# Last feed-forward block: regrouping of hidden tiles between the plain products and the seven-product block scheme, with the matching weight plan and down projection

A Trainium2 kernel in Tile, reviewed for correctness before it was run.

## The reference

~~~python
import math
import jax, jax.numpy as jnp
from jax import lax
import numpy as np
D_MODEL = 1024
BATCH = 1
SEQ = 512
DEPTH = 2
N_MIXERS = 2
N_A_LAYERS = (DEPTH + 1) // 2
N_B_LAYERS = DEPTH // 2
DA_HEADS = 8
DA_HEAD_DIM = 64
DA_V_DIM = 2 * DA_HEAD_DIM
Q_BLOCK = 128
REL_BUCKETS = 32
REL_MAX_EXACT = REL_BUCKETS // 2
REL_MAX_DIST = 128
SGU_CHUNK = 128
SGU_WIDTH = D_MODEL
SGU_GROUPS = 8
SGU_GROUP_DIM = SGU_WIDTH // SGU_GROUPS
D_FF = 2816
N_MOD = 9
EPS = 1e-6
NEG_INF = -1e30
kernel_name = 'hybrid_diffattn_sgu_macaron'
def rms_norm(x, g):
    x32 = x.astype(jnp.float32)
    y = x32 * lax.rsqrt(jnp.mean(x32 * x32, axis=-1, keepdims=True) + EPS)
    return (y * g.astype(jnp.float32)).astype(x.dtype)
def layer_norm(x, g, b):
    x32 = x.astype(jnp.float32)
    mu = jnp.mean(x32, axis=-1, keepdims=True)
    xc = x32 - mu
    y = xc * lax.rsqrt(jnp.mean(xc * xc, axis=-1, keepdims=True) + EPS)
    return (y * g.astype(jnp.float32) + b.astype(jnp.float32)).astype(x.dtype)
def modulate(h, shift, scale):
    return h * (1.0 + scale[:, None, :]) + shift[:, None, :]
def swiglu(h, wg, wu, wd):
    return (jax.nn.silu(h @ wg) * (h @ wu)) @ wd
def t5_bucket(rel):
    n = jnp.maximum(rel, 0)
    nf = jnp.maximum(n, 1).astype(jnp.float32)
    large = REL_MAX_EXACT + (jnp.log(nf / REL_MAX_EXACT) / math.log(REL_MAX_DIST / REL_MAX_EXACT)
                             * (REL_BUCKETS - REL_MAX_EXACT)).astype(jnp.int32)
    large = jnp.minimum(large, REL_BUCKETS - 1)
    return jnp.where(n < REL_MAX_EXACT, n, large)
def diff_attention(h, w_qkv, q_g, k_g, lq1, lk1, lq2, lk2, subln_g, w_o, rel_bias, lambda_init):
    B, S, _ = h.shape
    q, k, v = jnp.split(h @ w_qkv, 3, axis=-1)
    q = rms_norm(q.reshape(B, S, DA_HEADS, 2, DA_HEAD_DIM), q_g)
    k = rms_norm(k.reshape(B, S, DA_HEADS, 2, DA_HEAD_DIM), k_g)
    v32 = v.reshape(B, S, DA_HEADS, DA_V_DIM).astype(jnp.float32)
    k32 = k.astype(jnp.float32)
    f32 = jnp.float32
    lam = (jnp.exp(jnp.sum(lq1.astype(f32) * lk1.astype(f32)))
           - jnp.exp(jnp.sum(lq2.astype(f32) * lk2.astype(f32))) + lambda_init)
    scale = 1.0 / math.sqrt(DA_HEAD_DIM)
    nb = S // Q_BLOCK
    qb = q.reshape(B, nb, Q_BLOCK, DA_HEADS, 2, DA_HEAD_DIM).transpose(1, 0, 2, 3, 4, 5)
    k_pos = jnp.arange(S, dtype=jnp.int32)
    table = rel_bias.astype(f32)
    def block(args):
        q_blk, bi = args
        q_pos = bi * Q_BLOCK + jnp.arange(Q_BLOCK, dtype=jnp.int32)
        rel = q_pos[:, None] - k_pos[None, :]
        bias = jnp.where((rel >= 0)[..., None], table[t5_bucket(rel)], NEG_INF)
        bias = bias.transpose(2, 0, 1)
        logits = jnp.einsum('bqhcd,bkhcd->bhcqk', q_blk.astype(f32), k32) * scale + bias[None, :, None]
        p = jax.nn.softmax(logits, axis=-1)
        attn = p[:, :, 0] - lam * p[:, :, 1]
        o = jnp.einsum('bhqk,bkhe->bqhe', attn, v32)
        o = rms_norm(o, subln_g) * (1.0 - lambda_init)
        return o.reshape(B, Q_BLOCK, DA_HEADS * DA_V_DIM).astype(h.dtype)
    out = lax.map(block, (qb, jnp.arange(nb, dtype=jnp.int32)))
    out = out.transpose(1, 0, 2, 3).reshape(B, S, DA_HEADS * DA_V_DIM)
    return out @ w_o
def spatial_gating(h, w_in, ln_g, ln_b, w_s, b_s, w_out):
    B, S, _ = h.shape
    z = jax.nn.gelu(h @ w_in, approximate=False)
    u, v = jnp.split(z, 2, axis=-1)
    v = layer_norm(v, ln_g, ln_b)
    nc = S // SGU_CHUNK
    v = v.reshape(B, nc, SGU_CHUNK, SGU_GROUPS, SGU_GROUP_DIM)
    causal = jnp.tril(jnp.ones((SGU_CHUNK, SGU_CHUNK), dtype=w_s.dtype))
    mixed = jnp.einsum('gts,bnsgc->bntgc', w_s * causal, v) + b_s.T[:, :, None]
    gated = u * mixed.reshape(B, S, SGU_WIDTH)
    return gated @ w_out
def _normal(k, shape, std):
    return jax.random.normal(k, shape, jnp.float32) * std
def setup_inputs(seed: int = 0) -> dict:
    key = jax.random.key(seed)
    ks = jax.random.split(key, 32)
    D, F = D_MODEL, D_FF
    gain = lambda k, shape: 1.0 + _normal(k, shape, 0.1)
    return {
        'x': _normal(ks[0], (BATCH, SEQ, D), 1.0),
        'c': _normal(ks[1], (BATCH, D), 1.0),
        'rel_bias': _normal(ks[2], (REL_BUCKETS, DA_HEADS), 0.5),
        'ada_w': _normal(ks[3], (DEPTH, D, N_MOD * D), 0.5 * D ** -0.5),
        'ada_b': _normal(ks[4], (DEPTH, N_MOD * D), 0.02),
        'ln_ffn1': gain(ks[5], (DEPTH, D)),
        'ffn1_wg': _normal(ks[6], (DEPTH, D, F), D ** -0.5),
        'ffn1_wu': _normal(ks[7], (DEPTH, D, F), D ** -0.5),
        'ffn1_wd': _normal(ks[8], (DEPTH, F, D), F ** -0.5),
        'ln_mix': gain(ks[9], (DEPTH, D)),
        'ln_ffn2': gain(ks[10], (DEPTH, D)),
        'ffn2_wg': _normal(ks[11], (DEPTH, D, F), D ** -0.5),
        'ffn2_wu': _normal(ks[12], (DEPTH, D, F), D ** -0.5),
        'ffn2_wd': _normal(ks[13], (DEPTH, F, D), F ** -0.5),
        'ln_out': gain(ks[14], (DEPTH, D)),
        'attn_w_qkv': _normal(ks[15], (N_A_LAYERS, D, 3 * D), D ** -0.5),
        'attn_q_norm': gain(ks[16], (N_A_LAYERS, DA_HEAD_DIM)),
        'attn_k_norm': gain(ks[17], (N_A_LAYERS, DA_HEAD_DIM)),
        'attn_lq1': _normal(ks[18], (N_A_LAYERS, DA_HEAD_DIM), 0.1),
        'attn_lk1': _normal(ks[19], (N_A_LAYERS, DA_HEAD_DIM), 0.1),
        'attn_lq2': _normal(ks[20], (N_A_LAYERS, DA_HEAD_DIM), 0.1),
        'attn_lk2': _normal(ks[21], (N_A_LAYERS, DA_HEAD_DIM), 0.1),
        'attn_subln': gain(ks[22], (N_A_LAYERS, DA_V_DIM)),
        'attn_w_o': _normal(ks[23], (N_A_LAYERS, D, D), D ** -0.5),
        'sgu_w_in': _normal(ks[24], (N_B_LAYERS, D, 2 * SGU_WIDTH), D ** -0.5),
        'sgu_ln_g': gain(ks[25], (N_B_LAYERS, SGU_WIDTH)),
        'sgu_ln_b': _normal(ks[26], (N_B_LAYERS, SGU_WIDTH), 0.02),
        'sgu_w_s': _normal(ks[27], (N_B_LAYERS, SGU_GROUPS, SGU_CHUNK, SGU_CHUNK), SGU_CHUNK ** -0.5),
        'sgu_b_s': gain(ks[28], (N_B_LAYERS, SGU_GROUPS, SGU_CHUNK)),
        'sgu_w_out': _normal(ks[29], (N_B_LAYERS, SGU_WIDTH, D), SGU_WIDTH ** -0.5),
    }
def reference(x, c, rel_bias, ada_w, ada_b, ln_ffn1, ffn1_wg, ffn1_wu, ffn1_wd, ln_mix,
              ln_ffn2, ffn2_wg, ffn2_wu, ffn2_wd, ln_out, attn_w_qkv, attn_q_norm, attn_k_norm,
              attn_lq1, attn_lk1, attn_lq2, attn_lk2, attn_subln, attn_w_o, sgu_w_in, sgu_ln_g,
              sgu_ln_b, sgu_w_s, sgu_b_s, sgu_w_out):
    c_act = jax.nn.silu(c)
    for i in range(DEPTH):
        mod = c_act @ ada_w[i] + ada_b[i]
        sh1, sc1, g1, sh2, sc2, g2, sh3, sc3, g3 = jnp.split(mod, N_MOD, axis=-1)
        h = modulate(rms_norm(x, ln_ffn1[i]), sh1, sc1)
        x = x + 0.5 * g1[:, None, :] * swiglu(h, ffn1_wg[i], ffn1_wu[i], ffn1_wd[i])
        h = modulate(rms_norm(x, ln_mix[i]), sh2, sc2)
        j = i // N_MIXERS
        if i % N_MIXERS == 0:
            lambda_init = 0.8 - 0.6 * math.exp(-0.3 * i)
            mix = diff_attention(h, attn_w_qkv[j], attn_q_norm[j], attn_k_norm[j], attn_lq1[j],
                                 attn_lk1[j], attn_lq2[j], attn_lk2[j], attn_subln[j], attn_w_o[j],
                                 rel_bias, lambda_init)
        else:
            mix = spatial_gating(h, sgu_w_in[j], sgu_ln_g[j], sgu_ln_b[j], sgu_w_s[j], sgu_b_s[j],
                                 sgu_w_out[j])
        x = x + g2[:, None, :] * mix
        h = modulate(rms_norm(x, ln_ffn2[i]), sh3, sc3)
        x = x + 0.5 * g3[:, None, :] * swiglu(h, ffn2_wg[i], ffn2_wu[i], ffn2_wd[i])
        x = rms_norm(x, ln_out[i])
    return x
_drawn_inputs = setup_inputs
def setup_inputs(seed=0):
    import zlib
    import numpy as np
    out = dict(_drawn_inputs(seed))
    spreads = {}
    factors = {'ln_ffn2': 2.696,
     'attn_q_norm': 4.105,
     'attn_k_norm': 4.92,
     'attn_lq2': 8.0,
     'attn_lk2': 6.542,
     'attn_subln': 2.725,
     'sgu_ln_g': 3.618,
     'sgu_ln_b': 8.0}
    for name, (base, spread) in spreads.items():
        noise = np.random.default_rng([zlib.crc32(name.encode()), seed]).standard_normal(out[name].shape)
        drawn = base * np.exp(spread * noise) if base else spread * noise
        out[name] = __import__('jax').numpy.asarray(drawn.astype(out[name].dtype))
    for name, factor in factors.items():
        out[name] = (out[name] * factor).astype(out[name].dtype)
    return out
~~~

## The kernel before

This version passed the check below.

Parts that the change does not touch are left out, as marked.

~~~python
import math
from contextlib import ExitStack
import numpy as np
import concourse.bass as bass
import concourse.tile as tile
from concourse import mybir
from concourse.masks import make_identity, make_lower_triangular
from concourse._compat import with_exitstack
F32 = mybir.dt.float32
F32R = mybir.dt.float32r
U32 = mybir.dt.uint32
I32 = mybir.dt.int32
AF = mybir.ActivationFunctionType
ALU = mybir.AluOpType
AX = mybir.AxisListType
P = 128
S = 512
D = 1024
KT = D // P
FF = 2816
FT = FF // P
H = 8
HD = 64
NB = S // P
EPS = 1e-6
NEG = -1e30
BUCKETS = 32
MAX_EXACT = 16
MAX_DIST = 128
NCOL = 640
# ... lines 31 to 53 left out
def macaron_kernel(ctx: ExitStack, tc: tile.TileContext, T: dict, out: bass.AP):
    nc = tc.nc
    V, A, PE, G, SY = (InOrder(tc, e) for e in (nc.vector, nc.scalar, nc.tensor, nc.gpsimd, nc.sync))
# ... lines 57 to 59 left out
    cst = ctx.enter_context(tc.tile_pool(name="cst", bufs=1))
    tiny = ctx.enter_context(tc.tile_pool(name="tiny", bufs=4))
    hxp = ctx.enter_context(tc.tile_pool(name="hxp", bufs=1))
    wrp = ctx.enter_context(tc.tile_pool(name="wrp", bufs=4))
    whp = ctx.enter_context(tc.tile_pool(name="whp", bufs=5))
    apool = ctx.enter_context(tc.tile_pool(name="apool", bufs=24))
    npool = ctx.enter_context(tc.tile_pool(name="npool", bufs=2))
    accp = ctx.enter_context(tc.tile_pool(name="accp", bufs=1))
    psm = ctx.enter_context(tc.tile_pool(name="psm", bufs=6, space=bass.MemoryType.PSUM))
    pss = ctx.enter_context(tc.tile_pool(name="pss", bufs=2, space=bass.MemoryType.PSUM))
    dram = ctx.enter_context(tc.tile_pool(name="dram", bufs=1, space=bass.MemoryType.DRAM))
# ... lines 71 to 74 left out
    def mm_bank():
        return psm.tile([P, 512], F32, tag="mm", name=nm("mm"))
    def sm_bank():
        return pss.tile([P, 512], F32, tag="sm", name=nm("sm"))
    def a_tile(dt=F32):
        return apool.tile([P, S], dt, tag="a", name=nm("a"))
# ... lines 81 to 89 left out
    def rsqrt(v, n):
        if n <= 4:
            y = tiny.tile([P, 32], F32, tag="rq_y", name=nm("rq_y"))
            G.tensor_tensor(out=y[:, :n], in0=v, in1=mhalf[:, :n], op=ALU.pow)
            return y[:, :n]
        i = tiny.tile([P, 32], U32, tag="rq_i", name=nm("rq_i"), bufs=2)
        j = tiny.tile([P, 32], I32, tag="rq_j", name=nm("rq_j"), bufs=2)
# ... lines 97 to 99 left out
        for it in range(3):
            t = tiny.tile([P, 32], F32, tag="rq_t", name=nm("rq_t"), bufs=2)
            tt(t[:, :n], y, y, ALU.mult)
            u = tiny.tile([P, 32], F32, tag="rq_u", name=nm("rq_u"), bufs=2)
            stt(u[:, :n], t[:, :n], -0.5, v, ALU.mult, ALU.mult)
            z = tiny.tile([P, 32], F32, tag="rq_y", name=nm("rq_y"))
# ... lines 106 to 108 left out
    ident = cst.tile([P, P], F32, name="ident")
    make_identity(nc, ident)
    mhalf = cst.tile([P, 32], F32, name="mhalf")
    V.memset(mhalf, -0.5)
    ones = cst.tile([P, 1], F32, name="ones")
    V.memset(ones, 1.0)
    warm = tiny.tile([P, 1], F32, tag="warm", name="warm")
# ... lines 116 to 118 left out
    ones_r = cst.tile([P, P], F32R, name="ones_r")
    V.tensor_copy(out=ones_r, in_=ones_f)
    x = [hxp.tile([P, S], F32, name=f"x{d}") for d in range(KT)]
    h_hi = [hxp.tile([P, S], F32R, name=f"hh{d}") for d in range(KT)]
    h_lo = [hxp.tile([P, S], F32R, name=f"hl{d}") for d in range(KT)]
    ada_w, ada_b = T["ada_w"], T["ada_b"]
    plan = []
    def add_w(key, parts, k, n):
        plan.append(dict(key=key, parts=parts, k=k, n=n, kind="w"))
    def wsrc(w, r0, k, c0, n):
        return w[r0 : r0 + k * P, c0 : c0 + n].rearrange("(k p) c -> p k c", p=P)
    class Stream:
# ... lines 131 to 136 left out
        def load(self, i):
# ... lines 138 to 144 left out
            r = wrp.tile([P, 1024], F32, tag="wr", name=nm("wr"))
# ... lines 146 to 150 left out
        def conv(self, i):
# ... lines 152 to 161 left out
            hi = whp.tile([P, 1024], F32R, tag="wh", name=nm("wh"))
            lo = whp.tile([P, 1024], F32R, tag="wl", name=nm("wl"))
# ... lines 164 to 167 left out
            )
        def get(self, key):
            pos = next(i for i, it in enumerate(plan) if it["key"] == key)
            while self.nload < min(len(plan), pos + 1 + self.ahead):
# ... lines 172 to 179 left out
    BLOCKS = ("A", "C+D", "C+D-A", "B", "A-C", "B+A-C-D", "D")
    fast_pool = [None]
    def raw_block(name):
        if name in "AB":
            return wrp.tile([P, 1024], F32, tag="wr", name=nm("wr"))
        return fast_pool[0].tile([P, 1024], F32, tag="wq", name=nm("wq"), bufs=3)
    def sum_block(it):
        raw, name = it["raw"], it["name"]
        if name == "C+D":
            raw["S"] = fast_pool[0].tile([P, 1024], F32, tag="ws", name=nm("ws"), bufs=1)
            tt(raw["S"], raw["C"], raw["D"], ALU.add)
            r = raw["S"]
        elif name == "C+D-A":
            r = raw["S"]
            tt(r, r, raw["A"], ALU.subtract)
        elif name == "A-C":
            r = raw["A"]
            tt(r, r, raw.pop("C"), ALU.subtract)
        elif name == "B+A-C-D":
            r = raw["B"]
            tt(r, r, raw.pop("S"), ALU.subtract)
        else:
            r = raw[name]
        hi = whp.tile([P, 1024], F32R, tag="wh", name=nm("wh"))
        lo = whp.tile([P, 1024], F32R, tag="wl", name=nm("wl"))
        A.copy(out=hi, in_=r)
        tt(lo, r, hi.bitcast(F32), ALU.subtract)
        if name in ("A-C", "B+A-C-D", "D"):
            del raw[{"A-C": "A", "B+A-C-D": "B", "D": "D"}[name]]
        return tuple(z.rearrange("p (k c) -> p k c", k=4) for z in (hi, lo))
    mod = {}
    acc_of = {}
    def finish_mod(l, m, ps):
        o = cst.tile([P, KT], F32, name=f"mod{l}_{m}")
# ... lines 214 to 216 left out
        elif m % 3 == 1:
            t = tiny.tile([P, KT], F32, tag="modt", name=nm("modt"))
# ... lines 219 to 226 left out
    def ada_step(key, w):
        _, l, m, j = key
        if j == 0:
            acc_of[(l, m)] = accp.tile([P, D], F32, tag="acc", name=nm("acc"))
# ... lines 231 to 235 left out
        if j == KT - 1:
            for q in range(2):
                split_of[(l, m, q)] = split(a[:, q * S : (q + 1) * S])
            late.append([1, l, m])
    late, split_of = [], {}
    def flush_late(force=False):
        for it in list(late):
            if pend:
                return
            it[0] -= 1
            if it[0] <= 0 or force:
                late.remove(it)
                _, l, m = it
                col = tiny.tile([P, KT], F32, tag="mcol", name=nm("mcol"))
                for q in range(2):
                    hi, lo = split_of.pop((l, m, q))
                    ps = sm_bank()
                    PE.matmul(ps, lhsT=ones_r, rhs=hi, start=True, stop=False)
                    PE.matmul(ps, lhsT=ones_r, rhs=lo, start=False, stop=True)
                    for d in range(4):
                        jk = tiny.tile([P, P], F32, tag="junk", name=nm("junk"), bufs=1)
# ... lines 257 to 266 left out
    }
    def groups_of(first):
        if first:
            h1 = [[0, 1, 2]] + [[f, f + 1] for f in range(3, 11, 2)] + [[11]]
            h2 = [[f, f + 1] for f in range(12, 22, 2)]
        else:
            h1 = [[f, f + 1] for f in range(0, 12, 2)]
            h2 = [[f, f + 1] for f in range(12, 22, 2)]
        return h1, h2
    def kchunks(n):
        return [(k, min(4, n - k)) for k in range(0, n, 4)]
    def add_k(key, w, r0, nk, c0, n):
        for k0, kn in kchunks(nk):
            add_w(key + (k0,), [(0, n, wsrc(w, r0 + k0 * P, kn, c0, n))], kn, n)
    def get_k(key, nk):
        for k0, kn in kchunks(nk):
            hi, lo = st.get(key + (k0,))
            yield k0, kn, hi, lo
    def plan_down(tag, w, r0, n, final=False):
        pairs = range(2) if final and n > 4 else range(4)
        for pr in pairs:
            add_k((tag, pr), w, r0, n, pr * 256, 256)
        if final and n > 4:
            for k0 in range(0, n, 2):
                add_w((tag, "f", k0), [(0, 512, wsrc(w, r0 + k0 * P, 2, 512, 512))], 2, 512)
    FAST = ((1, 2),)
    def fast_parts():
        return [[0, 1]] + [list(range(f, f + 4)) for f in range(2, FT, 4)]
    def plan_fast(l, b):
        wg, wu, wd = ffn_w[(l, b)]
        parts = fast_parts()
        for n, fts in enumerate(parts):
            f0, nf = fts[0], len(fts)
            for m, w in (("g", wg), ("u", wu)):
                if nf == 2:
                    add_k((m, l, b, f0), w, 0, KT, f0 * P, 2 * P)
                    continue
                raw = {}
                block = lambda i, j: wsrc(w, 4 * j * P, 4, (f0 + 2 * i) * P, 2 * P)
                loads = {"A": [("A", block(0, 0))], "C+D": [("C", block(1, 0)), ("D", block(1, 1))],
                         "B": [("B", block(0, 1))]}
                for name in BLOCKS:
                    plan.append(dict(key=("s", m, l, b, f0, name), kind="s", name=name, raw=raw,
                                     parts=loads.get(name, ())))
            plan_down(("d", l, b, n), wd, f0 * P, nf, n == len(parts) - 1)
    def plan_ffn(l, b):
        if (l, b) in FAST:
            return plan_fast(l, b)
        wg, wu, wd = ffn_w[(l, b)]
        first = (l, b) == (0, 1)
        for hf, gr in enumerate(groups_of(first)):
            for fts in gr:
                n = len(fts) * P
                if len(fts) == 3:
                    for k in range(KT):
                        add_w(("u0", k), [(0, n, wsrc(wg, k * P, 1, 0, n)), (n, n, wsrc(wu, k * P, 1, 0, n))], 1, 2 * n)
                else:
                    add_k(("g", l, b, fts[0]), wg, 0, KT, fts[0] * P, n)
                    add_k(("u", l, b, fts[0]), wu, 0, KT, fts[0] * P, n)
            f0 = gr[0][0]
            nf = sum(len(g) for g in gr)
            plan_down(("d", l, b, hf), wd, f0 * P, nf, hf == 1)
    plan_ffn(0, 1)
    w_qkv, w_o = T["attn_w_qkv"][0], T["attn_w_o"][0]
    def plan_proj(p):
        for k0 in range(0, KT, 2):
            add_w(("qk", p, k0), [(i * 256, 256, wsrc(w_qkv, k0 * P, 2, i * D + p * 256, 256)) for i in range(2)], 2, 512)
        add_k(("v", p), w_qkv, 0, KT, 2 * D + p * 256, 256)
    for p in range(4):
        plan_proj(p)
    plan_down(("o", 0), w_o, 0, 4)
    plan_down(("o", 1), w_o, 4 * P, 4, True)
    n_mix = len(plan)
    plan_ffn(0, 2)
    plan_ffn(1, 1)
    n_gate = len(plan)
    w_in, w_out = T["sgu_w_in"][0], T["sgu_w_out"][0]
    for cc in range(2):
        for k0 in range(0, KT, 2):
            add_w(("sv", cc, k0), [(0, 512, wsrc(w_in, k0 * P, 2, D + cc * 512, 512))], 2, 512)
    for cc in range(4):
        add_k(("su", cc), w_in, 0, KT, cc * 256, 256)
    plan_down(("s",), w_out, 0, KT, True)
    plan_ffn(1, 2)
    adas = [(l, m) for l in range(2) for m in range(9)][0:]
    adas = [a for a in adas if a not in ((0, 0), (0, 1))]
    items = []
    for l, m in adas:
        for j in range(KT):
            items.append(
                dict(
                    key=("ada", l, m, j),
                    kind="ada",
                    k=1,
                    n=D,
                    parts=[(0, D, wsrc(ada_w[l], j * P, 1, m * D, D))],
                )
            )
    merged = []
    rest = 0
    for i, it in enumerate(plan):
        merged.append(it)
        l = items[0]["key"][1] if items else 2
        rest -= 1
        key = it["key"]
        edge = "f" in key or (key[0] in ("g", "u") and key[3] == 0)
        if rest <= 0 and True and ((l == 0 and i >= 8) or (l == 1 and i >= n_mix and (i % 2 == 0 or i >= n_gate + 8))):
            merged.append(items.pop(0))
            if merged[-1]["key"][3] == KT - 1:
                rest = 3
    assert not items
    plan[:] = merged
    in_order(True, V, A, PE, G, SY)
    rows0 = a_tile()
    SY.dma_start(out=rows0[0:KT, :P], in_=T["c"].rearrange("o (k p) -> (o k) p", p=P))
    nc.scalar.dma_start(out=rows0[0:72, P : 2 * P], in_=ada_b[0].rearrange("(r p) -> r p", p=P))
    nc.scalar.dma_start(out=rows0[0:KT, 2 * P : 3 * P], in_=T["ln_ffn1"][0].rearrange("(r p) -> r p", p=P))
    start_pool = tc.tile_pool(name="start", bufs=2)
# ... lines 385 to 391 left out
    def load_ada(k, m):
        w = ada_t[k, m] = sp.tile([P, KT, P], F32, tag="ada0", name=nm("ada0"), bufs=6)
# ... lines 394 to 408 left out
    c_col = cst.tile([P, KT], F32, name="c_col")
    cols0 = cst.tile([P, 80], F32, name="cols0")
# ... lines 411 to 413 left out
    PE.transpose(pc[:, KT + 72 : KT + 80], rows0[0:KT, 2 * P : 3 * P], ident[:KT, :KT])
    A.activation(c_col, pc[:, :KT], AF.Silu)
    A.copy(out=cols0, in_=pc[:, KT : KT + 80])
    adab = [cols0[:, 0:72], None]
# ... lines 418 to 420 left out
    def small_inputs():
        rows = a_tile()
        for l in range(2):
            c0 = l * P
            nc.gpsimd.dma_start(out=rows[0:72, c0 : c0 + P], in_=ada_b[l].rearrange("(r p) -> r p", p=P))
            for i, name in enumerate(("ln_ffn1", "ln_mix", "ln_ffn2", "ln_out")):
                nc.gpsimd.dma_start(
                    out=rows[72 + 8 * i : 80 + 8 * i, c0 : c0 + P], in_=T[name][l].rearrange("(r p) -> r p", p=P)
# ... lines 429 to 434 left out
    def small_columns(rows):
        for l, n in ((0, 107), (1, 104)):
            pr = sm_bank()
            PE.transpose(pr[:, :n], rows[:n, l * P : (l + 1) * P], ident[:n, :n])
            cc = cst.tile([P, P], F32, name=f"cols{l + 1}")
# ... lines 440 to 443 left out
            if l == 0:
                par["qn"], par["kn"] = cc[:, 104:105], cc[:, 105:106]
                par["sub"] = cst.tile([P, 1], F32, name="sub_col")
                ts(par["sub"], cc[:, 106:107], 0.8, ALU.mult)
    def attn_inputs():
# ... lines 449 to 456 left out
        sc = dram.tile([H, NCOL], F32, name="sc")
        nc.gpsimd.dma_start(out=sc[:, :S], in_=tab[:H])
        nc.gpsimd.dma_start(out=sc[:, S:], in_=tail[:H, : NCOL - S])
        par["bias"] = dram.tile([H, P, S], F32, name="bias")
# ... lines 461 to 467 left out
        par["ls"] = cst.tile([P, 2], F32, name="ls")
# ... lines 469 to 480 left out
    class Norm:
        def __init__(self, Acol, sh, pre=None):
            self.A, self.sh, self.pre = Acol, sh, pre
            self.n = {}
            self.ssq = npool.tile([P, S], F32, tag="ssq", name=nm("ssq"), bufs=1)
            if pre is not None:
                self.ss2 = npool.tile([P, S], F32, tag="ss2", name=nm("ss2"), bufs=1)
                self.A2 = cst.tile([P, KT], F32, name=nm("A2"))
                tt(self.A2, Acol, pre, ALU.mult)
        def add(self, d, sl):
            for gi, dst in ((0, self.ssq), (1, getattr(self, "ss2", None))):
# ... lines 492 to 497 left out
                else:
                    sq = npool.tile([P, S], F32, tag="sq", name=nm("sq"))
# ... lines 500 to 502 left out
        def s1(self, hf):
# ... lines 504 to 510 left out
            v = tiny.tile([P, 4], F32, tag="nv", name=nm("nv"))
            ts(v[:, 0:2], ps[:, 0:2], 1.0 / D, ALU.mult, EPS, ALU.add)
            if self.pre is not None:
                m = tiny.tile([P, 2], F32, tag="nw", name=nm("nw"))
# ... lines 515 to 520 left out
        def s2(self, hf):
            R = sm_bank()
            bcast_tokens(self.r if self.pre is None else self.rr, (0, 1), R)
            if self.pre is not None:
                for i in range(2):
                    PE.matmul(R[:, 256 + i * P : 256 + (i + 1) * P],
                              lhsT=self.r[:, i : i + 1].broadcast_to([P, P]), rhs=ident, start=True, stop=True)
            sl = slice(hf * 256, hf * 256 + 256)
            for k in range(KT):
                make_h(k, sl, R[:, :256], (self.A2 if self.pre is not None else self.A), self.sh)
            if self.pre is not None:
                Rx = a_tile()[:, :256]
                V.tensor_copy(out=Rx, in_=R[:, 256:])
                rescale.append((sl, self.pre, Rx))
    pend = []
    rescale = []
    def rescale_x():
        in_order(True, V)
        while rescale:
            sl, pre, Rx = rescale.pop()
            for k in range(KT):
                stt(x[k][:, sl], x[k][:, sl], pre[:, k : k + 1], Rx, ALU.mult, ALU.mult)
        in_order(False, V)
    def tick():
        if pend:
            pend.pop(0)()
    def make_h(k, sl, R, Acol, sh):
        n = sl.stop - sl.start
        t = a_tile() if n == S else npool.tile([P, 256], F32, tag="t", name=nm("t"))
        stt(t, x[k][:, sl], Acol[:, k : k + 1], R, ALU.mult, ALU.mult)
        A.activation(h_hi[k][:, sl], t, AF.Identity, bias=sh[:, k : k + 1])
        stt(h_lo[k][:, sl], t, sh[:, k : k + 1], h_hi[k][:, sl].bitcast(F32), ALU.add, ALU.subtract)
    def mm3(ps, w_hi, w_lo, a_hi, a_lo, first, last):
        PE.matmul(ps, lhsT=w_hi, rhs=a_hi, start=first, stop=False)
        PE.matmul(ps, lhsT=w_hi, rhs=a_lo, start=False, stop=False)
        PE.matmul(ps, lhsT=w_lo, rhs=a_hi, start=False, stop=last)
    def glu(pg, pu, fp):
        s = fp.tile([P, S], F32, tag="silu", name=nm("silu"))
        A.activation(s, pg, AF.Silu)
        tt(s, s, pu, ALU.mult)
        return split(s)
    def split(v):
        hi, lo = a_tile(F32R), a_tile(F32R)
        A.copy(out=hi, in_=v)
        tt(lo, v, hi.bitcast(F32), ALU.subtract)
        return hi, lo
    def tm_block(dst, W, t):
        tok = slice(t * P, t * P + P)
        for k0, kn, wh, wl in W:
            for k in range(kn):
                kk = k0 + k
                PE.matmul(dst, lhsT=h_hi[kk][:, tok], rhs=wh[:, k], start=kk == 0, stop=False)
                PE.matmul(dst, lhsT=h_hi[kk][:, tok], rhs=wl[:, k], start=False, stop=False)
                PE.matmul(dst, lhsT=h_lo[kk][:, tok], rhs=wh[:, k], start=False, stop=kk == KT - 1)
    def token_major(key, done):
        W = list(get_k(key, KT))
        for tp in range(2):
            ps = mm_bank()
            for t2 in range(2):
                tm_block(ps[:, t2 * 256 : t2 * 256 + 256], W, 2 * tp + t2)
# ... lines 581 to 583 left out
    def token_wide(key, done):
        W = [(k0, 2) + st.get(key + (k0,)) for k0 in range(0, KT, 2)]
        for t in range(NB):
            ps = mm_bank()
            for q in range(2):
                tm_block(ps, W[2 * q : 2 * q + 2], t)
                if q == 1:
                    done(t, ps)
                yield 2.75
    def down(tag, acts, gate, norm=None):
        for _ in down_g(tag, acts, gate, norm):
            pass
    def down_g(tag, acts, gate, norm=None):
        na = len(acts)
        full = slice(0, S)
        halves = [slice(0, 256), slice(256, 512)]
        def evac(ps, d, sl):
            stt(x[d][:, sl], ps, gate[:, d : d + 1], x[d][:, sl], ALU.mult, ALU.add)
            if norm is not None:
                norm.add(d, sl)
        def block(ps, wh, wl, c, k0, kn, sl):
            cs = slice(c * P, c * P + P)
            for k in range(kn):
                hi, lo = acts[k0 + k]
                mm3(ps, wh[:, k, cs], wl[:, k, cs], hi[:, sl], lo[:, sl], k0 + k == 0, k0 + k == na - 1)
        def later(hf):
            return [lambda: norm.s1(hf), lambda: norm.s2(hf)]
        npair = 4 if norm is None else 2 if na > 4 else 0
        for pr in range(npair):
            ps = [mm_bank(), mm_bank()]
            for k0, kn, wh, wl in get_k((tag, pr), na):
                for e in range(2):
                    block(ps[e], wh, wl, e, k0, kn, full)
                    yield kn * 0.65
            for e in range(2):
                evac(ps[e], 2 * pr + e, full)
        if norm is None:
            return
        if na > 4:
            W = [(k0, 2) + st.get((tag, "f", k0)) for k0 in range(0, na, 2)]
            for e in range(4):
                ps = mm_bank()
                for k0, kn, wh, wl in W:
                    block(ps[:, :256], wh, wl, e, k0, kn, halves[0])
                evac(ps[:, :256], 4 + e, halves[0])
            pend.extend(later(0))
            pb = [mm_bank() for _ in range(4)]
            for n, (k0, kn, wh, wl) in enumerate(W[:-3]):
                for e in range(4):
                    block(pb[e][:, :256], wh, wl, e, k0, kn, halves[1])
                if n in (0, 2):
                    tick()
            while pend:
                tick()
            for e in range(4):
                for k0, kn, wh, wl in W[-3:]:
                    block(pb[e][:, :256], wh, wl, e, k0, kn, halves[1])
                evac(pb[e][:, :256], 4 + e, halves[1])
        else:
            W = [next(iter(get_k((tag, pr), na))) for pr in range(4)]
            for hf in range(2):
                for d in range(KT):
                    k0, kn, wh, wl = W[d // 2]
                    ps = mm_bank()
                    block(ps[:, :256], wh, wl, d % 2, k0, kn, halves[hf])
                    evac(ps[:, :256], d, halves[hf])
                    if hf == 1 and d in (1, 5):
                        tick()
# ... lines 652 to 654 left out
    def ffn(l, b, norm_next):
        gate = lambda: mod[(l, 2 if b == 1 else 8)]
        with tc.tile_pool(name=nm("ffn"), bufs=2) as fp:
            h1, h2 = groups_of((l, b) == (0, 1))
            for hf, gr in enumerate((h1, h2)):
                acts = []
                for gi, fts in enumerate(gr):
                    n = len(fts)
                    pg = [mm_bank() for _ in fts]
                    if n == 3:
                        pu = [mm_bank() for _ in fts]
                        start_products(pg + pu)
                        rows = small_inputs()
                    elif hf == 0 and gi == 0:
                        pu = [mm_bank() for _ in fts]
                        G = list(get_k(("g", l, b, fts[0]), KT))
                        U = list(get_k(("u", l, b, fts[0]), KT))
                        for tf in range(2):
                            sl = slice(tf * 256, tf * 256 + 256)
                            for k in range(KT):
                                if tf == 0 and k in (2, 6):
                                    tick()
                                for W, pp in ((G, pg), (U, pu)):
                                    k0, _, wh, wl = W[k // 4]
                                    for i in range(n):
                                        cs = slice(i * P, i * P + P)
                                        mm3(pp[i][:, sl], wh[:, k - k0, cs], wl[:, k - k0, cs],
                                            h_hi[k][:, sl], h_lo[k][:, sl], k == 0, k == KT - 1)
                    else:
                        for key in "gu":
                            if key == "u":
                                pu = [mm_bank() for _ in fts]
                            pp = pg if key == "g" else pu
                            for k0, kn, wh, wl in get_k((key, l, b, fts[0]), KT):
                                for i in range(n):
                                    cs = slice(i * P, i * P + P)
                                    for k in range(kn):
                                        mm3(pp[i], wh[:, k, cs], wl[:, k, cs], h_hi[k0 + k], h_lo[k0 + k],
                                            k0 + k == 0, k0 + k == KT - 1)
                    for i in range(n):
                        acts.append(glu(pg[i], pu[i], fp))
                    if gi == 1:
                        rescale_x()
# ... lines 698 to 700 left out
                if hf == 0:
                    down(("d", l, b, 0), acts, gate())
                else:
                    down(("d", l, b, 1), acts, gate(), norm_next())
    def first_pair(l, b, fts, pg, pu):
        G_ = list(get_k(("g", l, b, fts[0]), KT))
        U_ = list(get_k(("u", l, b, fts[0]), KT))
        for tf in range(2):
            sl = slice(tf * 256, tf * 256 + 256)
            for k in range(KT):
                if tf == 0 and k in (2, 6):
                    tick()
                for W, pp in ((G_, pg), (U_, pu)):
                    k0, _, wh, wl = W[k // 4]
                    for i in range(2):
                        cs = slice(i * P, i * P + P)
                        mm3(pp[i][:, sl], wh[:, k - k0, cs], wl[:, k - k0, cs],
                            h_hi[k][:, sl], h_lo[k][:, sl], k == 0, k == KT - 1)
    def ffn_fast(l, b, norm_next):
        gate = lambda: mod[(l, 2 if b == 1 else 8)]
        t0, t1 = slice(0, 256), slice(256, 512)
        with tc.tile_pool(name=nm("fast"), bufs=1) as fp:
            fast_pool[0] = fp
            parts = fast_parts()
            gu = [fp.tile([P, 4, S], F32, tag=t, name=nm(t)) for t in ("gt", "ut")]
            pg, pu = [mm_bank() for _ in range(2)], [mm_bank() for _ in range(2)]
            first_pair(l, b, parts[0], pg, pu)
            acts = []
            for i in range(2):
                s = gu[0][:, i]
                A.activation(s, pg[i], AF.Silu)
                tt(s, s, pu[i], ALU.mult)
                acts.append(split(s))
            rescale_x()
            top, bot = (fp.tile([P, 4, S], F32, tag=t, name=nm(t)) for t in ("gt", "ut"))
            for k in range(KT):
                tt((top, bot)[k // 4][:, k % 4], h_hi[k].bitcast(F32), h_lo[k].bitcast(F32), ALU.add)
            tt(top[:, :, t0], top[:, :, t1], top[:, :, t0], ALU.subtract)
            tt(top[:, :, t1], bot[:, :, t1], top[:, :, t1], ALU.subtract)
            tt(bot[:, :, t1], bot[:, :, t1], top[:, :, t0], ALU.subtract)
            tt(bot[:, :, t0], bot[:, :, t0], bot[:, :, t1], ALU.subtract)
            def operand(v):
                his, los = [], []
                for q in range(2):
                    hi, lo = (a_tile(F32R).rearrange("p (k t) -> p k t", k=2) for _ in range(2))
                    A.copy(out=hi, in_=v[:, 2 * q : 2 * q + 2])
                    tt(lo, v[:, 2 * q : 2 * q + 2], hi.bitcast(F32), ALU.subtract)
                    his += [hi[:, k] for k in range(2)]
                    los += [lo[:, k] for k in range(2)]
                return his, los
            ops = {
                "A": ([h_hi[k][:, t0] for k in range(4)], [h_lo[k][:, t0] for k in range(4)]),
                "B": ([h_hi[k][:, t0] for k in range(4, 8)], [h_lo[k][:, t0] for k in range(4, 8)]),
                "B+A-C-D": ([h_hi[k][:, t1] for k in range(4, 8)], [h_lo[k][:, t1] for k in range(4, 8)]),
                "C+D": operand(top[:, :, t0]),
                "C+D-A": operand(bot[:, :, t1]),
                "A-C": operand(top[:, :, t1]),
            }
            for k in range(4):
                A.copy(out=h_hi[k][:, t1], in_=bot[:, k, t0])
                tt(h_lo[k][:, t1], bot[:, k, t0], h_hi[k][:, t1].bitcast(F32), ALU.subtract)
            ops["D"] = ([h_hi[k][:, t1] for k in range(4)], [h_lo[k][:, t1] for k in range(4)])
            down(("d", l, b, 0), acts, gate())
            def product(bank, m, f0, name, first=False):
                wh, wl = st.get(("s", m, l, b, f0, name))
                hi, lo = ops[name]
                for e in range(2):
                    cs = slice(e * P, e * P + P)
                    ps = bank[:, e * 256 : e * 256 + 256]
                    for k in range(4):
                        for j, (w_, h_) in enumerate(((wh, hi), (wh, lo), (wl, hi))):
                            PE.matmul(ps, lhsT=w_[:, k, cs], rhs=h_[k], start=first and e == k == j == 0,
                                      stop=e == 1 and k == 3 and j == 2, skip_group_check=True)
            for n, fts in enumerate(parts[1:], 1):
                f0 = fts[0]
                tiles, last = [], []
                for m in "gu":
                    t = fp.tile([P, 4, S], F32, tag=m + "t", name=nm(m + "t"))
                    v = lambda i, sl: t[:, 2 * i : 2 * i + 2, sl]
                    X, Y, Z = mm_bank(), mm_bank(), mm_bank()
                    x3, y3, z3 = (z.rearrange("p (e t) -> p e t", e=2) for z in (X, Y, Z))
                    product(X, m, f0, "A", True)
                    product(Z, m, f0, "C+D", True)
                    A.copy(out=v(0, t0), in_=x3)
                    product(X, m, f0, "C+D-A")
                    A.copy(out=v(1, t1), in_=z3)
                    A.copy(out=v(0, t1), in_=x3)
                    product(Y, m, f0, "B", True)
                    tt(v(0, t0), v(0, t0), y3, ALU.add)
                    product(X, m, f0, "A-C")
                    tt(v(1, t1), v(1, t1), x3, ALU.add)
                    product(Z, m, f0, "B+A-C-D")
                    tt(v(0, t1), v(0, t1), z3, ALU.add)
                    product(X, m, f0, "D")
                    tiles.append(t)
                    last.append(x3)
                    if m == "g":
                        A.activation(t[:, 0:2], t[:, 0:2], AF.Silu)
                        A.activation(v(1, t1), v(1, t1), AF.Silu)
                        A.activation(v(1, t0), x3, AF.Silu)
                g, u = tiles
                tt(g[:, 0:2], g[:, 0:2], u[:, 0:2], ALU.mult)
                acts = [split(g[:, i]) for i in range(2)]
                tt(g[:, 2:4, t1], g[:, 2:4, t1], u[:, 2:4, t1], ALU.mult)
                tt(g[:, 2:4, t0], g[:, 2:4, t0], last[1], ALU.mult)
                acts += [split(g[:, i]) for i in range(2, 4)]
                if n == len(parts) - 1:
                    down(("d", l, b, n), acts, gate(), norm_next())
                else:
                    down(("d", l, b, n), acts, gate())
            fast_pool[0] = None
    sp2 = tiny.tile([P, 2, NB], F32, tag="ss0", name="sp2")
    sh0 = cst.tile([P, KT], F32, name="sh0")
    A0 = cst.tile([P, KT], F32, name="A0")
    pg_of = {0: sm_bank()}
    def take_x(q):
# ... lines 817 to 819 left out
        for k in range(4 * q, 4 * q + 4):
            pt = mm_bank()
            for t in range(NB):
                PE.transpose(pt[:, t * P : (t + 1) * P], xtok[t][q][:, (k % 4) * P : (k % 4 + 1) * P], ident)
# ... lines 824 to 831 left out
    def scale_done(k):
        tmp = tiny.tile([P, 1], F32, tag="st", name=nm("st"))
# ... lines 834 to 857 left out
    def h_high(k):
        A.activation(h_hi[k], h_t[k], AF.Identity, bias=sh0[:, k : k + 1])
    def h_low(k):
        stt(h_lo[k], h_t.pop(k), sh0[:, k : k + 1], h_hi[k].bitcast(F32), ALU.add, ALU.subtract)
    w_parts = {}
    def w_high(k):
        hi = whp.tile([P, 1024], F32R, tag="wh", name=nm("wh"))
        lo = whp.tile([P, 1024], F32R, tag="wl", name=nm("wl"))
        w_parts[k] = st.raw.pop(k)[:, :768], hi[:, :768], lo[:, :768]
        A.copy(out=w_parts[k][1], in_=w_parts[k][0])
        st.nconv += 1
# ... lines 869 to 873 left out
    ss = tiny.tile([P, NB], F32, tag="ss1", name="ss0")
    tt(ss, sp2[:, 0], sp2[:, 1], ALU.add)
    v0 = tiny.tile([P, NB], F32, tag="v0", name="v0")
# ... lines 877 to 929 left out
    with tc.tile_pool(name="attn", bufs=2) as at:
        le = tiny.tile([P, 2], F32, tag="le", name="le")
        A.activation(le, par["ls"], AF.Exp)
        nlam = cst.tile([P, 1], F32, name="nlam")
# ... lines 934 to 936 left out
        R = {}
        def proj(p):
            res = R[p] = {}
            sst = tiny.tile([P, 32], F32, tag="qss", name=nm("qss"))
            qk = at.tile([P, NB, 512], F32, tag="qk", name=nm("qk"), bufs=1)
            v = at.tile([P, NB, 256], F32, tag="v", name=nm("v"))
# ... lines 943 to 949 left out
            def norm_qk():
                vv = tiny.tile([P, 32], F32, tag="qv", name=nm("qv"))
# ... lines 952 to 956 left out
            def turn(key, gc, hh):
# ... lines 958 to 961 left out
                z = at.tile([P, S], F32, tag="qkT", name=nm("qkT"), bufs=6)
# ... lines 963 to 982 left out
        def stage_a(n):
            p, hh, i = steps[n]
            if hh == 0 and i == 0:
                MMs[p] = at.tile([P, 2, S], F32, tag="M", name=nm("M"), bufs=1)
                nc.sync.dma_start(out=MMs[p], in_=bias[2 * p : 2 * p + 2].rearrange("h p c -> p h c"))
            M = MMs[p][:, hh]
# ... lines 989 to 991 left out
            mx = tiny.tile([P, 2], F32, tag="mx", name=nm("mx"))
            sm = tiny.tile([P, 2], F32, tag="esum", name=nm("esum"))
            for cc in range(2):
                cs = slice(cc * HD, cc * HD + HD)
                L = mm_bank()
# ... lines 997 to 1001 left out
            nmx = tiny.tile([P, 2], F32, tag="nmx", name=nm("nmx"))
# ... lines 1003 to 1006 left out
            rs = tiny.tile([P, 2], F32, tag="rs", name=nm("rs"))
            V.reciprocal(out=rs, in_=sm)
            nr = tiny.tile([P, 1], F32, tag="nr", name=nm("nr"))
# ... lines 1010 to 1022 left out
        def stage_c(n):
# ... lines 1024 to 1038 left out
            ss_ = tiny.tile([P, NB], F32, tag="oss", name=nm("oss"))
            V.reduce_sum(out=ss_[:, :nt], in_=sq.rearrange("p (t d) -> p t d", d=P), axis=AX.X)
            vv = tiny.tile([P, NB], F32, tag="ov", name=nm("ov"))
# ... lines 1042 to 1045 left out
            oo[p, hh, i + 1 - nt] = o
            waiting.append((n + (5 if nt == NB else 2), (p, hh, i + 1 - nt, nt)))
        def stage_d(p, hh, t0, nt):
            o = oo.pop((p, hh, t0))
# ... lines 1050 to 1076 left out
        NS = len(steps)
# ... lines 1078 to 1107 left out
    with tc.tile_pool(name="sgu", bufs=1) as sg:
        tril = sg.tile([P, P], F32, name="tril")
        make_lower_triangular(nc, tril)
        lng = sg.tile([P, D], F32, name="lng")
        nc.gpsimd.dma_start(out=lng, in_=T["sgu_ln_g"][0].partition_broadcast(P))
        lnb = sg.tile([P, D], F32, name="lnb")
        nc.gpsimd.dma_start(out=lnb, in_=T["sgu_ln_b"][0].partition_broadcast(P))
        bsb = sg.tile([P, 8, P], F32, name="bsb")
# ... lines 1116 to 1119 left out
        wT = sg.tile([P, 8, P], F32, name="wT")
# ... lines 1121 to 1132 left out
        mv = sg.tile([P, NB, 2], F32, name="mv")
        for t in range(NB):
            bs = tiny.tile([P, 2, 6], F32, tag="bst", name=nm("bst"))
# ... lines 1136 to 1138 left out
        lv_ = tiny.tile([P, NB], F32, tag="lnv", name="lnv")
# ... lines 1140 to 1161 left out
        for g in range(8):
# ... lines 1163 to 1166 left out
            m = sg.tile([P, S], F32, tag="mixt", name=nm("mixt"), bufs=2)
# ... lines 1168 to 1191 left out
_INS = [
# ... lines 1193 to 1197 left out
def kernel(**inputs):
# ... lines 1199 to 1202 left out
    for name in _INS:
        a = np.ascontiguousarray(inputs[name])
        arrays[f"in_{name}_dram"] = a
        aps[name] = nc.dram_tensor(
            f"in_{name}_dram", a.shape, mybir.dt.from_np(a.dtype), kind="ExternalInput"
        ).ap()
    out = nc.dram_tensor("out_0_dram", (1, S, D), F32, kind="ExternalOutput").ap()
# ... lines 1210 to 1214 left out
~~~

## The change

The last feed-forward block multiplies groups of four hidden tiles with a seven-product block scheme, after a leading part of two tiles done with ordinary products. The change widens that leading part to six tiles, computed as three pairs, and leaves four groups of four for the block scheme. One down projection then covers all six leading tiles, and the weight plan is reordered to match. The split point in the final down loop is also written so that it works for short weight lists.

~~~diff
--- before.py
+++ after.py
@@ -290,26 +290,28 @@
             for k0 in range(0, n, 2):
                 add_w((tag, "f", k0), [(0, 512, wsrc(w, r0 + k0 * P, 2, 512, 512))], 2, 512)
     FAST = ((1, 2),)
     def fast_parts():
-        return [[0, 1]] + [list(range(f, f + 4)) for f in range(2, FT, 4)]
+        quads = [[list(range(f, f + 4))] for f in range(6, 22, 4)]
+        return [[[0, 1], [2, 3], [4, 5]]] + quads
     def plan_fast(l, b):
         wg, wu, wd = ffn_w[(l, b)]
         parts = fast_parts()
-        for n, fts in enumerate(parts):
-            f0, nf = fts[0], len(fts)
-            for m, w in (("g", wg), ("u", wu)):
-                if nf == 2:
-                    add_k((m, l, b, f0), w, 0, KT, f0 * P, 2 * P)
-                    continue
-                raw = {}
-                block = lambda i, j: wsrc(w, 4 * j * P, 4, (f0 + 2 * i) * P, 2 * P)
-                loads = {"A": [("A", block(0, 0))], "C+D": [("C", block(1, 0)), ("D", block(1, 1))],
-                         "B": [("B", block(0, 1))]}
-                for name in BLOCKS:
-                    plan.append(dict(key=("s", m, l, b, f0, name), kind="s", name=name, raw=raw,
-                                     parts=loads.get(name, ())))
-            plan_down(("d", l, b, n), wd, f0 * P, nf, n == len(parts) - 1)
+        for n, part in enumerate(parts):
+            for fts in part:
+                f0 = fts[0]
+                for m, w in (("g", wg), ("u", wu)):
+                    if len(fts) == 2:
+                        add_k((m, l, b, f0), w, 0, KT, f0 * P, 2 * P)
+                        continue
+                    raw = {}
+                    block = lambda i, j: wsrc(w, 4 * j * P, 4, (f0 + 2 * i) * P, 2 * P)
+                    loads = {"A": [("A", block(0, 0))], "C+D": [("C", block(1, 0)), ("D", block(1, 1))],
+                             "B": [("B", block(0, 1))]}
+                    for name in BLOCKS:
+                        plan.append(dict(key=("s", m, l, b, f0, name), kind="s", name=name, raw=raw,
+                                         parts=loads.get(name, ())))
+            plan_down(("d", l, b, n), wd, part[0][0] * P, sum(map(len, part)), n == len(parts) - 1)
     def plan_ffn(l, b):
         if (l, b) in FAST:
             return plan_fast(l, b)
         wg, wu, wd = ffn_w[(l, b)]
@@ -627,17 +629,18 @@
                     block(ps[:, :256], wh, wl, e, k0, kn, halves[0])
                 evac(ps[:, :256], 4 + e, halves[0])
             pend.extend(later(0))
             pb = [mm_bank() for _ in range(4)]
-            for n, (k0, kn, wh, wl) in enumerate(W[:-3]):
+            cut = len(W) - min(3, len(W) - 1)
+            for n, (k0, kn, wh, wl) in enumerate(W[:cut]):
                 for e in range(4):
                     block(pb[e][:, :256], wh, wl, e, k0, kn, halves[1])
                 if n in (0, 2):
                     tick()
             while pend:
                 tick()
             for e in range(4):
-                for k0, kn, wh, wl in W[-3:]:
+                for k0, kn, wh, wl in W[cut:]:
                     block(pb[e][:, :256], wh, wl, e, k0, kn, halves[1])
                 evac(pb[e][:, :256], 4 + e, halves[1])
         else:
             W = [next(iter(get_k((tag, pr), na))) for pr in range(4)]
@@ -715,24 +718,37 @@
                     for i in range(2):
                         cs = slice(i * P, i * P + P)
                         mm3(pp[i][:, sl], wh[:, k - k0, cs], wl[:, k - k0, cs],
                             h_hi[k][:, sl], h_lo[k][:, sl], k == 0, k == KT - 1)
+    def products(l, b, fts, pg, pu):
+        for key, pp in (("g", pg), ("u", pu)):
+            for k0, kn, wh, wl in get_k((key, l, b, fts[0]), KT):
+                for i in range(len(fts)):
+                    cs = slice(i * P, i * P + P)
+                    for k in range(kn):
+                        mm3(pp[i], wh[:, k, cs], wl[:, k, cs], h_hi[k0 + k], h_lo[k0 + k],
+                            k0 + k == 0, k0 + k == KT - 1)
     def ffn_fast(l, b, norm_next):
         gate = lambda: mod[(l, 2 if b == 1 else 8)]
         t0, t1 = slice(0, 256), slice(256, 512)
         with tc.tile_pool(name=nm("fast"), bufs=1) as fp:
             fast_pool[0] = fp
             parts = fast_parts()
-            gu = [fp.tile([P, 4, S], F32, tag=t, name=nm(t)) for t in ("gt", "ut")]
-            pg, pu = [mm_bank() for _ in range(2)], [mm_bank() for _ in range(2)]
-            first_pair(l, b, parts[0], pg, pu)
-            acts = []
-            for i in range(2):
-                s = gu[0][:, i]
-                A.activation(s, pg[i], AF.Silu)
-                tt(s, s, pu[i], ALU.mult)
-                acts.append(split(s))
+            def pair(fts, first):
+                pg, pu = [mm_bank() for _ in range(2)], [mm_bank() for _ in range(2)]
+                if first:
+                    first_pair(l, b, fts, pg, pu)
+                else:
+                    products(l, b, fts, pg, pu)
+                acts, s = [], fp.tile([P, 4, S], F32, tag="gt", name=nm("gt"))
+                for i in range(2):
+                    A.activation(s[:, i], pg[i], AF.Silu)
+                    tt(s[:, i], s[:, i], pu[i], ALU.mult)
+                    acts.append(split(s[:, i]))
+                return acts
+            acts = pair(parts[0][0], True) + pair(parts[0][1], False)
             rescale_x()
+            acts += pair(parts[0][2], False)
             top, bot = (fp.tile([P, 4, S], F32, tag=t, name=nm(t)) for t in ("gt", "ut"))
             for k in range(KT):
                 tt((top, bot)[k // 4][:, k % 4], h_hi[k].bitcast(F32), h_lo[k].bitcast(F32), ALU.add)
             tt(top[:, :, t0], top[:, :, t1], top[:, :, t0], ALU.subtract)
@@ -770,10 +786,10 @@
                     for k in range(4):
                         for j, (w_, h_) in enumerate(((wh, hi), (wh, lo), (wl, hi))):
                             PE.matmul(ps, lhsT=w_[:, k, cs], rhs=h_[k], start=first and e == k == j == 0,
                                       stop=e == 1 and k == 3 and j == 2, skip_group_check=True)
-            for n, fts in enumerate(parts[1:], 1):
-                f0 = fts[0]
+            for n, part in enumerate(parts[1:], 1):
+                f0 = part[0][0]
                 tiles, last = [], []
                 for m in "gu":
                     t = fp.tile([P, 4, S], F32, tag=m + "t", name=nm(m + "t"))
                     v = lambda i, sl: t[:, 2 * i : 2 * i + 2, sl]
~~~

## The check

The check is the build for the chip, then a run in the instruction-level simulator with its race detector on. The run must end, and the outputs must be finite and agree with the reference within bounds. The ways it can end:

A. it passes
B. a data race: two accesses to the same memory (SBUF, PSUM or DRAM) that nothing orders, a PSUM bank conflict among them
C. a semaphore race: a wait that different increments can meet, or an increment or clear that is not ordered with a wait and can change what the wait sees
D. deadlock or hang: instructions wait on each other for ever, whether the build finds the cycle, the simulator stops, or the run times out
E. NaN or inf turns up in an output or on the way
F. wrong values: finite, but they differ from the reference by more than the check allows
G. a read of memory that was never written or still holds another tile's data, or an access out of bounds
H. the build refuses the kernel: no space, an operand or instruction that the hardware rules do not allow, or a check of the builder such as low-precision accumulation
I. the chip stops the program with an error

## The review, before the run

**Tile coverage and indices.** `fast_parts()` now gives `[[0,1],[2,3],[4,5]]` and the quads starting at 6, 10, 14 and 18. Every one of the 22 hidden tiles appears once. A quad part is `[[6,7,8,9]]`, so `f0 = part[0][0]` is 6. Nothing later in that loop uses the removed name `fts`. `plan_down` receives row `part[0][0] * P` and count 6 or 4. The `acts` list is built in order 0 to 5, so `acts[k0 + k]` meets the right rows of `wd`.

**Plan against consumption.** The plan for part 0 is g0,u0,g2,u2,g4,u4, then the down items. `first_pair`, `products` twice and `down` ask for them in that order, with keys `(m, l, b, f0) + (k0,)`. Six rows chunk as (0,4),(4,2). The two-tile, 256-column chunk already occurs for ten-tile halves. The lambda `block` is called at once, so late binding does no harm.

**Ada merge.** The fast plan drops from 98 to 92 items. The layer-1 modulation items run out near plan index 254, and this block starts at 261. `assert not items` and the earlier merge are unaffected.

**Raw weight blocks.** `raw_block` needs `fast_pool[0]`. The first "s" item now lies 20 items into the block instead of 8, so look-ahead reaches it later. Order within the `wr`, `wq`, `ws`, `wh` and `wl` tags keeps its pattern.

**Slots of tag "a" (24), the place that deserves the least trust.** Part 0 holds 6 × 2 = 12 tiles until its down. The three `operand` calls take 3 × 2 × 2 = 12 more. That is exactly 24. `Rx` tiles exist only with a `pre` norm, which is consumed by `rescale_x()` in the earlier block.

The first quad's eight split tiles must wait for the part-0 down. That down needs only `acts`, its own `wh`/`wl` chunks, two `mm` banks and `x`. Its weight chunks precede the quads' in tag order, and without `norm` it takes no "a" tile. Nothing there waits on a quad, so there is no cycle. Even one stray live tile would only delay the operands until that down. Later quads see 12 operand tiles plus 12 free slots, as before.

**Tag "gt", one slot.** Three `pair` tiles, then `top`, then the quad tiles pass through it. Each is last read by its own `split` or `operand`, with no dependence on its successor. Only `s[:, 0]` and `s[:, 1]` are read, and both are written first. The old unused "ut" tile is gone. SBUF size is unchanged.

**PSUM.** A pair needs four of the six `mm` banks. The next pair's `pg` fit in the other two, and its `pu` wait for banks that the previous pair's activation or multiply frees. `products` starts each full bank at `k0 + k == 0` and ends at `KT - 1`. No two accumulation groups share a bank here.

**Overwrite of h.** `A.copy(out=h_hi[k][:, t1], ...)` destroys part of `h`. All three pairs read `h_hi` and `h_lo` before it in the code, so Tile orders the write after their matmuls. `ops["D"]` is formed after that. Pending norm work still runs in `first_pair` at k 2 and 6.

**`rescale_x()` between pairs.** `rescale` is empty in this block, so `x` is untouched. The down adds to `x` afterwards anyway.

**`cut`.** For 5 weight chunks it is 2, and for 4 it is 1, the same as `W[:-3]`. No final down has 3 chunks. The final part has four tiles and takes the other branch.

**Numerics.** Four more tiles use the direct three-term product instead of the differenced scheme, so error should not grow.

A 94, B 1, C 0.5, D 2, E 0.3, F 1, G 0.5, H 0.5, I 0.2.

Forecast: A.

## The result

The version passed the check. It also gave the right result on a Trainium2 chip.

## An earlier try

An earlier version of this change gave wrong values:

~~~text
output 0 (1, 512, 1024): relative error 2.640e-01 (under 2e-2 is asked for); farthest at (0, 387, 319): -1.6579655408859253 for 2.3847904205322266
~~~

From that version to this one:

~~~diff
--- before.py
+++ after.py
@@ -285,21 +285,20 @@
     def plan_down(tag, w, r0, n, final=False):
         pairs = range(2) if final and n > 4 else range(4)
         for pr in pairs:
             add_k((tag, pr), w, r0, n, pr * 256, 256)
         if final and n > 4:
             for k0 in range(0, n, 2):
                 add_w((tag, "f", k0), [(0, 512, wsrc(w, r0 + k0 * P, 2, 512, 512))], 2, 512)
     FAST = ((1, 2),)
     def fast_parts():
-        quads = [[list(range(f, f + 4))] for f in range(4, 20, 4)]
-        quads[-1].append([20, 21])
-        return [[[0, 1], [2, 3]]] + quads
+        quads = [[list(range(f, f + 4))] for f in range(6, 22, 4)]
+        return [[[0, 1], [2, 3], [4, 5]]] + quads
     def plan_fast(l, b):
         wg, wu, wd = ffn_w[(l, b)]
         parts = fast_parts()
         for n, part in enumerate(parts):
             for fts in part:
                 f0 = fts[0]
                 for m, w in (("g", wg), ("u", wu)):
                     if len(fts) == 2:
                         add_k((m, l, b, f0), w, 0, KT, f0 * P, 2 * P)
@@ -742,18 +741,19 @@
                     products(l, b, fts, pg, pu)
                 acts, s = [], fp.tile([P, 4, S], F32, tag="gt", name=nm("gt"))
                 for i in range(2):
                     A.activation(s[:, i], pg[i], AF.Silu)
                     tt(s[:, i], s[:, i], pu[i], ALU.mult)
                     acts.append(split(s[:, i]))
                 return acts
             acts = pair(parts[0][0], True) + pair(parts[0][1], False)
             rescale_x()
+            acts += pair(parts[0][2], False)
             top, bot = (fp.tile([P, 4, S], F32, tag=t, name=nm(t)) for t in ("gt", "ut"))
             for k in range(KT):
                 tt((top, bot)[k // 4][:, k % 4], h_hi[k].bitcast(F32), h_lo[k].bitcast(F32), ALU.add)
             tt(top[:, :, t0], top[:, :, t1], top[:, :, t0], ALU.subtract)
             tt(top[:, :, t1], bot[:, :, t1], top[:, :, t1], ALU.subtract)
             tt(bot[:, :, t1], bot[:, :, t1], top[:, :, t0], ALU.subtract)
             tt(bot[:, :, t0], bot[:, :, t0], bot[:, :, t1], ALU.subtract)
             def operand(v):
                 his, los = [], []
@@ -814,20 +814,18 @@
                         A.activation(t[:, 0:2], t[:, 0:2], AF.Silu)
                         A.activation(v(1, t1), v(1, t1), AF.Silu)
                         A.activation(v(1, t0), x3, AF.Silu)
                 g, u = tiles
                 tt(g[:, 0:2], g[:, 0:2], u[:, 0:2], ALU.mult)
                 acts = [split(g[:, i]) for i in range(2)]
                 tt(g[:, 2:4, t1], g[:, 2:4, t1], u[:, 2:4, t1], ALU.mult)
                 tt(g[:, 2:4, t0], g[:, 2:4, t0], last[1], ALU.mult)
                 acts += [split(g[:, i]) for i in range(2, 4)]
-                if len(part) == 2:
-                    acts += pair(part[1], False)
                 if n == len(parts) - 1:
                     down(("d", l, b, n), acts, gate(), norm_next())
                 else:
                     down(("d", l, b, n), acts, gate())
             fast_pool[0] = None
     sp2 = tiny.tile([P, 2, NB], F32, tag="ss0", name="sp2")
     sh0 = cst.tile([P, KT], F32, name="sh0")
     A0 = cst.tile([P, KT], F32, name="A0")
     pg_of = {0: sm_bank()}
~~~

## Why

**The order of `pair` against the overwrite of `h` matters most.** `products` calls `mm3(pp[i], wh[:, k, cs], wl[:, k, cs], h_hi[k0 + k], h_lo[k0 + k], ...)`, which reads all eight tiles over all 512 tokens. Later in the function, for k below 4, `A.copy(out=h_hi[k][:, t1], in_=bot[:, k, t0])` and the matching `tt` into `h_lo` reuse the second token half as the "D" operand.

Write T0, T1 for the upper four channel tiles in the two token halves, and B0, B1 for the lower four. The four in-place subtractions leave B0 − B1 + T1 − T0 in `bot[:, :, t0]`. After the copy, `h_hi` plus `h_lo` in that quarter holds this sum and no longer T1. The other three quarters stay intact.

In this version all three `pair` calls stand before the overwrite, and before `top` and `bot` are formed. Their matmuls are earlier readers of the same bytes, so Tile holds the copy until they are done.

**The earlier try shows the slip.** There `acts += pair(part[1], False)` ran for tiles 20 and 21 after the last quad, long after the overwrite. Every access was ordered and every byte had been written, so the failure was finite wrong values, with relative error 2.640e-01. By the code, this slip reaches only tokens 256 to 511, and the farthest point reported is token 387.

The earlier try also gave the final down projection six tiles, hence three chunks in the `(tag, "f", k0)` path. That path covers channels 512 to 1023. The farthest point is channel 319, which the plain pairs produce. By the reference, an error in the channels of the later path could reach channel 319 only through the row norm's positive factor, and that cannot turn 2.38 into −1.66.

**Slots of tag "a".** Part 0 holds 6 × 2 = 12 tiles and the three `operand` calls hold 3 × 2 × 2 = 12, which fills `bufs=24` exactly. The holder's last reader, `down(("d", l, b, 0), acts, gate())`, stands before the quad loop. The waiter, the first quad's `split`, stands after it. That down allocates no "a" tile. A fourth pair in part 0 would ask for 16 + 12 = 28 before the down (not run).

**Tag "gt" with one slot.** Each pair's tile is last read by its own `split(s[:, i])`. Nothing in a pair needs a later holder of the slot, so the slot passes on in code order.

**Plan and down projection.** `plan_fast` lists g and u for tiles 0, 2 and 4, then eight down chunks. The code asks for them in the same order. `sum(map(len, part))` gives 6, and `acts` is filled in order 0 to 5, so each act meets its rows of `wd`.

**`cut`.** The final fast part now has four tiles and takes the `else` branch. The final downs that still reach `cut` have five or four chunks, giving 2 or 1, the same as `W[:-3]`. The new formula therefore changes nothing here; only the earlier try had three chunks.

**Not settled.** The try and this version differ in grouping as well as in the place of the pair, so no run changes the place alone. No run shows the margin under the error bound, or whether the direct products of four more tiles lowered the error. Parts of the weight stream and of the norms' callers are left out above.

## On a chip

A simulator pass leaves open what the silicon does by itself. Two engines meeting in one PSUM bank and quadrant, which the Trainium skill's page "PSUM — Partial Sum Buffer" says ends in an error status and mostly wrong data, are already among the races that the check names under B. Here the run on a Trainium2 chip gave the right result, so what the simulator leaves open is closed for the run made; nothing shown speaks for other runs or inputs.

## The review in hindsight

The forecast was right. The step that decided it is: "All three pairs read `h_hi` and `h_lo` before it in the code, so Tile orders the write after their matmuls." The earlier try failed just where that sentence would have been false.

One real flaw is the ranking. The review named the "a" slots as "the place that deserves the least trust" and put the overwrite of `h` further down in a few words. It did not say that `products` spans both token halves, so that any pair placed after the overwrite reads the "D" operand as if it were `h`.

The slot count of 24, the plan counts and the remark that no final down has three chunks all stand.

## What to carry to other kernels

When a buffer is reused in place for a derived operand, list every later reader of the old value each time work is regrouped. Dependency tracking orders accesses by the code as written, so a reader moved past the overwrite gets well-ordered but wrong data, here as finite values. Compare the place of the largest error with the slice that was overwritten: here both lay in the second token half.
